# mLSTM chunk loop: half-array query/key and state matmuls on unpadded queries, float32r mask operands, and a new PSUM layout for scores, key transpose and inter-chunk products

A Trainium2 kernel in raw Bass, reviewed for correctness before it was run.

## The reference

~~~python
import jax, jax.numpy as jnp
from jax import lax
import numpy as np
D_MODEL = 1024
BATCH = 1
SEQ = 1024
DEPTH = 1
ATTN_HEADS = 16
ATTN_KV_HEADS = 4
ATTN_HEAD_DIM = 64
ATTN_GROUPS = ATTN_HEADS // ATTN_KV_HEADS
ATTN_WIDTH = ATTN_HEADS * ATTN_HEAD_DIM
ATTN_KV_WIDTH = ATTN_KV_HEADS * ATTN_HEAD_DIM
WINDOW = 128
ATTN_BLOCK = 128
MLSTM_HEADS = 8
MLSTM_QK_DIM = 64
MLSTM_V_DIM = 128
MLSTM_QK_WIDTH = MLSTM_HEADS * MLSTM_QK_DIM
MLSTM_V_WIDTH = MLSTM_HEADS * MLSTM_V_DIM
MLSTM_CHUNK = 64
CONV_WIDTH = 4
FORGET_BIAS_LO = 3.0
FORGET_BIAS_HI = 6.0
M_INIT = -1e30
RMS_EPS = 1e-6
SPLIT_SIZES = (ATTN_WIDTH, ATTN_KV_WIDTH, ATTN_KV_WIDTH, ATTN_WIDTH,
               MLSTM_QK_WIDTH, MLSTM_QK_WIDTH, MLSTM_V_WIDTH, MLSTM_HEADS, MLSTM_HEADS,
               MLSTM_V_WIDTH, MLSTM_V_WIDTH, D_MODEL, D_MODEL)
SPLIT_IDX = tuple(sum(SPLIT_SIZES[:i + 1]) for i in range(len(SPLIT_SIZES) - 1))
PROJ_WIDTH = sum(SPLIT_SIZES)
F_GATE_OFFSET = sum(SPLIT_SIZES[:8])
kernel_name = 'hybrid_swa_sink_mlstm_gated_merge'
def rms_norm(x, w):
    xf = x.astype(jnp.float32)
    y = xf * lax.rsqrt(jnp.mean(xf * xf, axis=-1, keepdims=True) + RMS_EPS)
    return (y * w.astype(jnp.float32)).astype(x.dtype)
def head_rms_norm(h, w):
    y = h * lax.rsqrt(jnp.mean(h * h, axis=-1, keepdims=True) + RMS_EPS)
    return y * w.astype(jnp.float32).reshape(MLSTM_HEADS, MLSTM_V_DIM)
def sliding_window_sink_attention(q, k, v, sinks):
    B, T = q.shape[0], q.shape[1]
    nb = T // ATTN_BLOCK
    qb = q.reshape(B, nb, ATTN_BLOCK, ATTN_KV_HEADS, ATTN_GROUPS, ATTN_HEAD_DIM)
    kb = k.reshape(B, nb, ATTN_BLOCK, ATTN_KV_HEADS, ATTN_HEAD_DIM)
    vb = v.reshape(B, nb, ATTN_BLOCK, ATTN_KV_HEADS, ATTN_HEAD_DIM)
    def with_prev(t):
        prev = jnp.concatenate([jnp.zeros_like(t[:, :1]), t[:, :-1]], axis=1)
        return jnp.concatenate([prev, t], axis=2)
    kw, vw = with_prev(kb), with_prev(vb)
    scores = jnp.einsum('bnqkgd,bnskd->bnkgqs', qb, kw).astype(jnp.float32) * (ATTN_HEAD_DIM ** -0.5)
    blk = jnp.arange(nb)[:, None] * ATTN_BLOCK
    q_pos = blk + jnp.arange(ATTN_BLOCK)[None, :]
    k_pos = blk - ATTN_BLOCK + jnp.arange(2 * ATTN_BLOCK)[None, :]
    rel = q_pos[:, :, None] - k_pos[:, None, :]
    allowed = (rel >= 0) & (rel < WINDOW) & (k_pos[:, None, :] >= 0)
    scores = jnp.where(allowed[None, :, None, None], scores, -jnp.inf)
    sink = sinks.astype(jnp.float32).reshape(ATTN_KV_HEADS, ATTN_GROUPS)[None, None, :, :, None, None]
    sink = jnp.broadcast_to(sink, scores.shape[:-1] + (1,))
    probs = jax.nn.softmax(jnp.concatenate([scores, sink], axis=-1), axis=-1)[..., :-1]
    out = jnp.einsum('bnkgqs,bnskd->bnqkgd', probs.astype(v.dtype), vw)
    return out.reshape(B, T, ATTN_WIDTH)
def causal_depthwise_conv(u, w, b):
    out = lax.conv_general_dilated(u, w[:, None, :], window_strides=(1,),
                                   padding=[(CONV_WIDTH - 1, 0)],
                                   dimension_numbers=('NWC', 'WIO', 'NWC'),
                                   feature_group_count=u.shape[-1])
    return out + b
def mlstm_chunkwise(q, k, v, i_pre, f_pre):
    B, T, H, dk = q.shape
    dv = v.shape[-1]
    nc = T // MLSTM_CHUNK
    def chunked(t):
        return jnp.moveaxis(t.reshape((B, nc, MLSTM_CHUNK) + t.shape[2:]), 3, 1)
    q = chunked(q) * (dk ** -0.5)
    k = chunked(k)
    v = chunked(v)
    ig = chunked(i_pre)
    logf = jax.nn.log_sigmoid(chunked(f_pre))
    b = jnp.cumsum(logf, axis=-1)
    causal = jnp.tril(jnp.ones((MLSTM_CHUNK, MLSTM_CHUNK), dtype=bool))
    log_d = jnp.where(causal, b[..., :, None] - b[..., None, :] + ig[..., None, :], -jnp.inf)
    g = b[..., -1]
    a = g[..., None] - b + ig
    m_loc = jnp.max(a, axis=-1)
    wts = jnp.exp(a - m_loc[..., None])
    c_loc = jnp.einsum('bhcl,bhclv,bhclk->bhcvk', wts, v, k)
    n_loc = jnp.einsum('bhcl,bhclk->bhck', wts, k)
    def step(carry, inp):
        c, n, m = carry
        g_c, m_l, c_l, n_l = inp
        m_new = jnp.maximum(g_c + m, m_l)
        s_prev = jnp.exp(g_c + m - m_new)
        s_loc = jnp.exp(m_l - m_new)
        c_new = s_prev[..., None, None] * c + s_loc[..., None, None] * c_l
        n_new = s_prev[..., None] * n + s_loc[..., None] * n_l
        return (c_new, n_new, m_new), (c, n, m)
    init = (jnp.zeros((B, H, dv, dk), q.dtype), jnp.zeros((B, H, dk), q.dtype),
            jnp.full((B, H), M_INIT, q.dtype))
    xs = (jnp.moveaxis(g, 2, 0), jnp.moveaxis(m_loc, 2, 0),
          jnp.moveaxis(c_loc, 2, 0), jnp.moveaxis(n_loc, 2, 0))
    _, (c_prev, n_prev, m_prev) = lax.scan(step, init, xs)
    c_prev = jnp.moveaxis(c_prev, 0, 2)
    n_prev = jnp.moveaxis(n_prev, 0, 2)
    m_prev = jnp.moveaxis(m_prev, 0, 2)
    m_inter = b + m_prev[..., None]
    m_row = jnp.maximum(m_inter, jnp.max(log_d, axis=-1))
    s = jnp.einsum('bhclk,bhcsk->bhcls', q, k) * jnp.exp(log_d - m_row[..., None])
    inter = jnp.exp(m_inter - m_row)
    num = jnp.einsum('bhcls,bhcsv->bhclv', s, v) + inter[..., None] * jnp.einsum('bhcvk,bhclk->bhclv', c_prev, q)
    den = jnp.sum(s, axis=-1) + inter * jnp.einsum('bhck,bhclk->bhcl', n_prev, q)
    h = num / jnp.maximum(jnp.abs(den), jnp.exp(-m_row))[..., None]
    return jnp.moveaxis(h, 1, 3).reshape(B, T, H, dv)
def hybrid_layer(x, norm_w, w_in, b_in, attn_sinks, conv_w, conv_b, mlstm_norm_w,
                 w_branch_attn, w_branch_mlstm, w_out):
    B, T, _ = x.shape
    f32 = jnp.float32
    h = rms_norm(x, norm_w)
    proj = jnp.einsum('btd,de->bte', h, w_in) + b_in
    (a_q, a_k, a_v, a_z, m_q, m_k, m_v, m_i, m_f, m_o, m_z,
     g_attn, g_mlstm) = jnp.split(proj, SPLIT_IDX, axis=-1)
    attn = sliding_window_sink_attention(a_q.reshape(B, T, ATTN_HEADS, ATTN_HEAD_DIM),
                                         a_k.reshape(B, T, ATTN_KV_HEADS, ATTN_HEAD_DIM),
                                         a_v.reshape(B, T, ATTN_KV_HEADS, ATTN_HEAD_DIM),
                                         attn_sinks)
    branch_a = jnp.einsum('bte,ed->btd', attn * jax.nn.silu(a_z), w_branch_attn)
    qk = jax.nn.silu(causal_depthwise_conv(jnp.concatenate([m_q, m_k], axis=-1), conv_w, conv_b))
    mq, mk = jnp.split(qk, 2, axis=-1)
    h_tilde = mlstm_chunkwise(mq.reshape(B, T, MLSTM_HEADS, MLSTM_QK_DIM).astype(f32),
                              mk.reshape(B, T, MLSTM_HEADS, MLSTM_QK_DIM).astype(f32),
                              m_v.reshape(B, T, MLSTM_HEADS, MLSTM_V_DIM).astype(f32),
                              m_i.astype(f32), m_f.astype(f32))
    h_m = head_rms_norm(h_tilde, mlstm_norm_w).reshape(B, T, MLSTM_V_WIDTH).astype(x.dtype)
    h_m = jax.nn.sigmoid(m_o) * h_m * jax.nn.silu(m_z)
    branch_m = jnp.einsum('bte,ed->btd', h_m, w_branch_mlstm)
    merged = jax.nn.sigmoid(g_attn) * branch_a + jax.nn.sigmoid(g_mlstm) * branch_m
    return x + jnp.einsum('btd,de->bte', merged, w_out)
def setup_inputs(seed: int = 0) -> dict:
    key = jax.random.key(seed)
    ks = jax.random.split(key, 12)
    nrm = jax.random.normal
    x = nrm(ks[0], (BATCH, SEQ, D_MODEL), jnp.float32)
    norm_w = 1.0 + 0.02 * nrm(ks[1], (DEPTH, D_MODEL), jnp.float32)
    w_in = nrm(ks[2], (DEPTH, D_MODEL, PROJ_WIDTH), jnp.float32) * (D_MODEL ** -0.5)
    b_in = 0.01 * nrm(ks[3], (DEPTH, PROJ_WIDTH), jnp.float32)
    b_in = b_in.at[:, F_GATE_OFFSET:F_GATE_OFFSET + MLSTM_HEADS].add(
        jnp.linspace(FORGET_BIAS_LO, FORGET_BIAS_HI, MLSTM_HEADS, dtype=jnp.float32))
    attn_sinks = 0.5 * nrm(ks[4], (DEPTH, ATTN_HEADS), jnp.float32)
    conv_w = nrm(ks[5], (DEPTH, CONV_WIDTH, 2 * MLSTM_QK_WIDTH), jnp.float32) * (CONV_WIDTH ** -0.5)
    conv_b = 0.01 * nrm(ks[6], (DEPTH, 2 * MLSTM_QK_WIDTH), jnp.float32)
    mlstm_norm_w = 1.0 + 0.02 * nrm(ks[7], (DEPTH, MLSTM_V_WIDTH), jnp.float32)
    w_branch_attn = nrm(ks[8], (DEPTH, ATTN_WIDTH, D_MODEL), jnp.float32) * (ATTN_WIDTH ** -0.5)
    w_branch_mlstm = nrm(ks[9], (DEPTH, MLSTM_V_WIDTH, D_MODEL), jnp.float32) * (MLSTM_V_WIDTH ** -0.5)
    w_out = nrm(ks[10], (DEPTH, D_MODEL, D_MODEL), jnp.float32) * (D_MODEL ** -0.5)
    final_norm_w = 1.0 + 0.02 * nrm(ks[11], (D_MODEL,), jnp.float32)
    return {'x': x, 'norm_w': norm_w, 'w_in': w_in, 'b_in': b_in, 'attn_sinks': attn_sinks,
            'conv_w': conv_w, 'conv_b': conv_b, 'mlstm_norm_w': mlstm_norm_w,
            'w_branch_attn': w_branch_attn, 'w_branch_mlstm': w_branch_mlstm,
            'w_out': w_out, 'final_norm_w': final_norm_w}
def reference(x, norm_w, w_in, b_in, attn_sinks, conv_w, conv_b, mlstm_norm_w,
              w_branch_attn, w_branch_mlstm, w_out, final_norm_w):
    for layer in range(DEPTH):
        x = hybrid_layer(x, norm_w[layer], w_in[layer], b_in[layer], attn_sinks[layer],
                         conv_w[layer], conv_b[layer], mlstm_norm_w[layer],
                         w_branch_attn[layer], w_branch_mlstm[layer], w_out[layer])
    return rms_norm(x, final_norm_w)
_drawn_inputs = setup_inputs
def setup_inputs(seed=0):
    import zlib
    import numpy as np
    out = dict(_drawn_inputs(seed))
    spreads = {}
    factors = {'norm_w': 6.757,
     'attn_sinks': 200.0,
     'conv_b': 64.0,
     'mlstm_norm_w': 110.849,
     'final_norm_w': 22.621}
    for name, (base, spread) in spreads.items():
        noise = np.random.default_rng([zlib.crc32(name.encode()), seed]).standard_normal(out[name].shape)
        drawn = base * np.exp(spread * noise) if base else spread * noise
        out[name] = __import__('jax').numpy.asarray(drawn.astype(out[name].dtype))
    for name, factor in factors.items():
        out[name] = (out[name] * factor).astype(out[name].dtype)
    return out
~~~

## The kernel before

This version passed the check below.

Parts that the change does not touch are left out, as marked.

~~~python
import concourse.bass as bass
from concourse import mybir
from contextlib import ExitStack
F32 = mybir.dt.float32
F32R = mybir.dt.float32r
BF16 = mybir.dt.bfloat16
I8 = mybir.dt.int8
ALU = mybir.AluOpType
ACT = mybir.ActivationFunctionType
AXX = mybir.AxisListType.X
ds = bass.ds
P = 128
D = 1024
T = 1024
KT = D // P
NB = T // P
HEADS, KV, HD = 16, 4, 64
GR = HEADS // KV
MH, MK, MV = 8, 64, 128
PAIRS = MH // 2
EPS = 1e-6
NEG = -1e30
BANK = 512
Q0, K0, V0, Z0 = 0, 1024, 1280, 1536
MQ0, MK0, MV0, MI0, MF0, MO0, MZ0, GA0, GM0 = 2560, 3072, 3584, 4608, 4616, 4624, 5648, 6672, 7696
R_Q, R_K, R_V, R_Z, R_MQ, R_MK, R_MV, R_O, R_MZ, R_GA, R_GM = 0, 8, 10, 12, 20, 24, 28, 36, 44, 52, 60
R_NORM, R_MNORM, R_CONVW, R_CONVB, ROWS = 68, 76, 84, 116, 124
S1, S2, S3, S4, S5 = 0, 5, 29, 37, 77
S6 = 85
GATES = 1
TERMS = 3
MMS = 2 * KT * TERMS
COPIED = 5
# ... lines 34 to 44 left out
        body(i)
def build(nc, x, norm_w, w_in, b_in, sinks, conv_w, conv_b, mnorm_w, wba, wbm, w_out, fnorm_w, out):
    ctx = ExitStack()
    with ctx:
        def sb(name, shape, dt=F32, stack=None):
            return (stack or ctx).enter_context(nc.sbuf_tensor(name, shape, dt))
        def sem(name):
            return ctx.enter_context(nc.semaphore(name))
        hT_hi = sb("hT_hi", [P, KT, T], F32R)
        hT_lo = sb("hT_lo", [P, KT, T], F32R)
        w_raw = sb("w_raw", [P, 2, KT, P])
        w_hi = [sb(f"w_hi{s}", [P, KT, P], F32R) for s in range(2)]
        w_lo = [sb(f"w_lo{s}", [P, KT, P], F32R) for s in range(2)]
        ev = [sb(f"ev{s}", [P, T]) for s in range(2)]
        ident = sb("ident", [P, P])
        ident_b = sb("ident_b", [P, P], BF16)
        par = sb("par", [P, ROWS])
        par_half = sb("par_half", [P, ROWS])
        from_prev = sb("from_prev", [P, P], I8)
        cur_T = sb("cur_T", [P, P])
        prev_T = sb("prev_T", [P, P])
        causal = sb("causal", [P, P], BF16)
        ones_r = sb("ones_r", [40, P], F32R)
        head_col = sb("head_col", [40, MH])
        pair_mask = sb("pair_mask", [MH, PAIRS, NB])
        decay_rows = sb("decay_rows", [MH, PAIRS, NB])
        decay_tab = sb("decay_tab", [P, PAIRS, NB])
        gate_bias = sb("gate_bias", [40, 1])
        sink_tab = sb("sink_tab", [P, HEADS])
        zero_col = sb("zero_col", [P, 1])
        neg_col = sb("neg_col", [P, 1])
        sumsq = sb("sumsq", [P, 2 * NB])
        rstd = sb("rstd", [P, 2 * NB])
        m_before = sb("m_before", [MH, NB])
        decay = sb("decay", [MH, NB])
        row_max = sb("row_max", [P, GR])
        neg_max = sb("neg_max", [P, GR])
# ... lines 82 to 96 left out
        (gate_T, c_split), (th0,) = aliased([
            [("gate_T", [P, NB, 4, MH]), ("c_split", [40, T])],
            [("th0", [P, T])]])
        ctx.enter_context(nc.sbuf_tensor("hold_gates", [P, 5, 2 * P], F32))
        (xs,), gt, (U,), (wo_hi,) = aliased([
            [("xs", [P, NB, T])],
            [(f"gt{i}", [P, T]) for i in range(7)] + [("gt_r", [P, T], F32R)],
            [("U", [P, KT, T])],
            [("wo_hi", [P, KT, T], F32R)]])
        ctx.enter_context(nc.sbuf_tensor("hold_u", [P, KT, T], F32))
        att, (u_hi, u_lo), ml, (merged, wo_lo, th1), (_, wo_raw) = aliased([
            [("k_dup", [P, KV, T]), ("v_tok", [P, NB, KV * HD]), ("k_hi", [P, T], F32R), ("k_lo", [P, T], F32R), ("v_head", [P, NB, HD]),
             ("q_split", [P, GR, T], F32R), ("silu_z", [P, 2, T]),
             ("probs0", [P, GR, P]), ("probs1", [P, GR, P]), ("pT_cur", [P, GR, P]), ("pT_prev", [P, GR, P])],
            [("u_hi", [P, KT, T], F32R), ("u_lo", [P, KT, T], F32R)],
            [("raw_q", [P, T + 3]), ("raw_k", [P, T + 3]), ("mq_pad", [P, 2, T]), ("mk_T", [P, T]),
             ("v1", [P, NB, 2, MV + 1]), ("h_tok", [P, NB, 2, MV + 1]), ("gates", [P, 2, T]), ("z_buf", [P, T]),
             ("tanh_buf", [P, T]), ("dmat", [P, 2, P]), ("s_T", [P, 2, P]), ("inter", [P, 2, MV + 1]),
             ("k_w", [P, 2, MK]), ("state", [P, MV + 1]), ("c_heads", [40, 2, T], F32R), ("junk", [P, MV])],
            [("merged", [P, KT, T]), ("wo_lo", [P, KT, T], F32R), ("th1", [P, T])],
            [("under_merged", [P, KT, T]), ("wo_raw", [P, KT, T])]])
        k_dup, v_tok, k_hi, k_lo, v_head, q_split, silu_z, probs0, probs1, pT_cur, pT_prev = att
        probs = [probs0, probs1]
        param_rows = pT_prev[:, 0, :]
        ones8 = pT_cur[0:MH, 0, :]
        parity_sel = pT_cur[0:MH, 1, :]
        (raw_q, raw_k, mq_pad, mk_T, v1, h_tok, gates, z_buf, tanh_buf, dmat, s_T, inter, k_w, state,
         c_heads, junk) = ml
        g_i, g_f, g_t1, g_t2, g_t3, g_t4, g_t5 = gt[:7]
        c_hi = gt[7]
        ps = ctx.enter_context(nc.psum_tensor("ps", [P, 8, BANK], F32))
        BANKS = [[0, 2, 4, 5, 6, 7, 1, 3], [4, 5, 1, 3, 6, 7, 4, 5]]
        FRESH = 6
        X = [4, 5, 6, 7]
        def dense_ps(t):
            return ps[:, 2 * slot(t):2 * slot(t) + 2, :].rearrange("p b n -> p (b n)")
        scr_a = nc.dram_tensor("branch_a_scratch", [KT, P, T], F32).ap()
        scr_g = nc.dram_tensor("tanh_gm_scratch", [KT, P, T], F32).ap()
        params_in = sem("params_in")
        bias_in = sem("bias_in")
        x_in = [sem(f"x_in{t}") for t in range(NB)]
        gate_slot_clear = sem("gate_slot_clear")
        w_in_sem = [sem(f"w_landed{s}") for s in range(2)]
        w_split = sem("w_split")
        tile_done = sem("tile_done")
        tile_out = sem("tile_out")
        consts_made = sem("consts_made")
        params_T = sem("params_T")
        params_ready = sem("params_ready")
        x_sumsq = sem("x_sumsq")
# ... lines 147 to 242 left out
        def _(sp):
            for t in range(4):
                sp.dma_start(xs[:, t, :], x_rows[:, t, :]).then_inc(x_in[t], 16)
            for row, src in ((R_Q, b_in[0:MI0]), (R_O, b_in[MO0:GM0 + D]), (R_NORM, norm_w),
                             (R_MNORM, mnorm_w), (R_CONVB, conv_b)):
                rows = src.shape[0] // P
                sp.dma_start(param_rows[row:row + rows, :], src.rearrange("(r n) -> r n", n=P)).then_inc(params_in, 16)
            sp.dma_start(param_rows[R_CONVW:R_CONVW + 32, :],
                          conv_w.rearrange("j (r n) -> (j r) n", n=P)).then_inc(params_in, 16)
# ... lines 252 to 283 left out
            def branch_m_step(i):
# ... lines 285 to 292 left out
                for j in range(2):
                    if later(i):
                        sp.wait_ge(wo_split, used[j])
                    sp.wait_ge(gm_out[j], stored)
                    sp.dma_start(th_gm[j][:], scr_g[ds(rows[j], 1)].rearrange("a p n -> p (a n)")).then_inc(th_in[j], 16)
                    row = ds(rows[j], 1)
                    sp.dma_start(merged[:, row, :], scr_a[row].rearrange("a p n -> p a n")).then_inc(merged_in[j], 16)
# ... lines 300 to 330 left out
            for s in range(2):
# ... lines 332 to 334 left out
                sp.wait_ge(branch_a_out[s], 16 * (KT // 2))
        @block.gpsimd
        def _(pool):
            gate_raw = w_raw[:, slot(GATES), :, 0:P // 2]
            nc.gpsimd.memset(sumsq[:], 0.0)
            nc.gpsimd.memset(gate_raw, 0.0).then_inc(gate_slot_clear, 1)
            def triangle(dst, inside, outside, base, free_step, chan):
                nc.gpsimd.memset(dst, inside)
                pool.drain()
                nc.gpsimd.affine_select(out=dst, in_=dst, compare_op=ALU.is_ge, fill=outside, base=base,
                                        pattern=[[free_step, P]], channel_multiplier=chan)
            nc.gpsimd.memset(ident[:], 0.0)
            nc.gpsimd.memset(zero_col[:], 0.0)
            nc.gpsimd.memset(neg_col[:], NEG)
            pool.drain()
            nc.gpsimd.affine_select(out=ident[:], in_=ident[:], compare_op=ALU.not_equal, fill=1.0, base=0,
                                    pattern=[[-1, P]], channel_multiplier=1)
            triangle(from_prev[:], 1.0, 0.0, -1, 1, -1)
            triangle(cur_T[:], 1.0, 0.0, 0, 1, -1)
            triangle(prev_T[:], 1.0, 0.0, -1, -1, 1)
            triangle(causal[:], 0.0, NEG, 0, 1, -1)
            nc.gpsimd.tensor_copy(ident_b[:], ident[:])
            nc.gpsimd.memset(ones_r[:].bitcast(F32), 1.0)
            nc.gpsimd.memset(ones8, 1.0)
            nc.gpsimd.memset(head_col[:], 0.0)
            nc.gpsimd.memset(parity_sel, 0.0)
            nc.gpsimd.memset(pair_mask[:], 1.0)
            pool.drain()
            for first in (0, 32):
                nc.gpsimd.affine_select(out=head_col[:], in_=head_col[:], compare_op=ALU.not_equal, fill=1.0,
                                        base=-first, pattern=[[-1, MH]], channel_multiplier=1)
                pool.drain()
            for q in range(PAIRS):
                v = parity_sel.rearrange("h (r m) -> h r m", r=2)
                nc.gpsimd.affine_select(out=v, in_=v, compare_op=ALU.not_equal, fill=1.0, base=-2 * q,
                                        pattern=[[-1, 2], [0, MK]], channel_multiplier=1)
                pool.drain()
            nc.gpsimd.affine_select(out=pair_mask[:], in_=pair_mask[:], compare_op=ALU.is_ge, fill=0.0, base=0,
                                    pattern=[[-2, PAIRS], [0, NB]], channel_multiplier=1)
            pool.drain()
            nc.gpsimd.affine_select(out=pair_mask[:], in_=pair_mask[:], compare_op=ALU.is_ge, fill=0.0, base=1,
                                    pattern=[[2, PAIRS], [0, NB]], channel_multiplier=-1).then_inc(consts_made, 1)
            def split(src, hi, lo):
                nc.gpsimd.tensor_tensor(hi, src, zero_col[:].to_broadcast(list(src.shape)), ALU.add)
                pool.drain()
                nc.gpsimd.tensor_tensor(lo, src, hi.bitcast(F32), ALU.subtract).then_inc(w_split, 1)
            def landed(t):
                return 16 * (t // 2 + 1) + (16 if t >= GATES and slot(t) == slot(GATES) else 0)
            def flat(a):
                return a.rearrange("p k n -> p (k n)")
            def split_tiles(first, i, per):
                for j in range(per):
                    s, t = slot(first + j), first + per * i + j
                    pool.wait_ge(w_in_sem[s], landed(first + j) + 8 * per * i)
                    until(pool, tile_done, t - 1)
                    if isinstance(t, int) and t == GATES:
# ... lines 391 to 400 left out
        def _(pe):
            def dense(t, s, lo, hi, rhs_hi=hT_hi, rhs_lo=hT_lo, gate=None, halves=False, half_way=None):
                for m in range(lo, hi):
# ... lines 404 to 414 left out
                    if half_way is not None and m == MMS // 2 - 1:
                        mm.then_inc(half_way, 1)
                if hi == MMS:
                    mm.then_inc(tile_done, 1)
            gate_from = 0
            pe.wait_ge(consts_made, 1)
            pe.wait_ge(params_in, 16 * 6)
            nc.tensor.transpose(ps[:, X[3], 0:ROWS], param_rows[0:ROWS, :], ident[0:ROWS, 0:ROWS]).then_inc(params_T, 1)
            def turn(t, k):
                banks = BANKS[t // 4]
                mm = nc.tensor.transpose(ps[:, banks[k], (t % 4) * P:(t % 4 + 1) * P],
                                         xs[:, t, k * P:(k + 1) * P], ident[:])
                if t % 4 == 3:
                    mm.then_inc(x_turned, 1)
            def turn_tile(t, features):
                pe.wait_ge(x_norm, t + 1)
# ... lines 431 to 438 left out
            def gate_tile(b, lo, hi):
# ... lines 440 to 445 left out
                if b == 1 and hi == 2 * KT:
                    mm.then_inc(tile_done, 1)
            dense(0, 0, 0, MMS // 2, gate=hT_lo_ready)
            gate_tile(0, 0, 6)
# ... lines 450 to 474 left out
            def turn_attention_v(n):
                pe.wait_ge(tile_out, 4 + n)
                for c in range(NB):
                    mm = nc.tensor.transpose(ps[:, X[2 * n + c // 4], (c % 4) * P:(c % 4 + 1) * P],
                                             ev[1 - n][:, c * P:(c + 1) * P], ident[:])
                mm.then_inc(v_turned, 1)
            turn_attention_v(0)
            def scores(n):
# ... lines 483 to 489 left out
            def attention_step(g):
# ... lines 491 to 507 left out
                for n in range(NB + 2):
# ... lines 509 to 520 left out
                    if n >= 2:
# ... lines 522 to 527 left out
                        for r in range(2):
                            o = ps[64 * r:64 * r + 64, X[3], 0:2 * P]
                            mm = nc.tensor.matmul(o, v_head[:, m, :], pT_cur[:, r:GR:2, :], start=True, stop=(m == 0))
                            if m:
                                mm = nc.tensor.matmul(o, v_head[:, m - 1, :], pT_prev[:, r:GR:2, :], start=False, stop=True)
                        mm.then_inc(pv_done, 1)
                    if 1 <= n <= NB:
                        pe.wait_ge(probs_ready, NB * g + n)
                        for h in range(GR):
                            mm = nc.tensor.transpose(ps[:, X[2], h * P:(h + 1) * P], probs[(n - 1) % 2][:, h, :], ident[:])
                        mm.then_inc(probs_turned, 1)
                    if n <= NB:
                        more(lead + (4 * MMS - lead - tail) * (n + 1) // (NB + 1))
# ... lines 541 to 548 left out
            def mlstm_step(p):
# ... lines 550 to 560 left out
                def turn_v(j):
                    pe.wait_ge(tile_out, t0 + 3 + j)
                    for c in range(NB):
                        mm = nc.tensor.transpose(ps[:, X[2 * j + c // 4], (c % 4) * P:(c % 4 + 1) * P],
                                                 ev[j][:, c * P:(c + 1) * P], ident[:])
                    mm.then_inc(m_v_turned, 1)
                if later(p):
                    pe.wait_ge(u_ready, KV + p)
                turn_v(0)
                more(12)
                turn_v(1)
                more(24)
                pe.wait_ge(m_qk, 2 * (p + 1))
                pe.wait_ge(m_tabs, p + 1)
                pe.wait_ge(m_v_ready, 2 * (p + 1))
                each = (5 * MMS - 24) // (2 * NB)
                for c in range(NB):
                    tok = slice(c * P, (c + 1) * P)
                    if c:
                        pe.wait_ge(m_inter, 7 * p + c - 1) if c > 1 else None
                        pe.wait_ge(m_decay, 8 * p + c)
                        pe.wait_ge(m_state, 8 * p + c)
                    nc.tensor.matmul(ps[:, X[0], 0:2 * P], ones_r[:], c_heads[:, :, tok], start=True, stop=False)
                    nc.tensor.matmul(ps[:, X[0], 0:2 * P], ident_b[:],
                                     causal[:].unsqueeze(1).to_broadcast([P, 2, P]), start=False, stop=True)
                    nc.tensor.matmul(ps[:, X[1], 0:2 * P], mk_T[:, tok], mq_pad[:, :, tok], start=True, stop=True)
                    mm = nc.tensor.transpose(ps[:, X[1], 2 * P:3 * P], mk_T[:, tok], ident[:])
                    if c:
                        for j in range(2):
                            mm = nc.tensor.matmul(ps[:, X[3], j * (MV + 1):(j + 1) * (MV + 1)], mq_pad[:, j, tok],
                                                  state[:], start=True, stop=True)
                    mm.then_inc(m_scores, 1)
                    more(24 + each * (2 * c + 1))
                    pe.wait_ge(m_sT, 8 * p + c + 1)
                    for j in range(2):
                        mm = nc.tensor.matmul(ps[:, X[2], j * (MV + 1):(j + 1) * (MV + 1)], s_T[:, j, :], v1[:, c, j, :],
                                              start=True, stop=True)
                    if c < NB - 1:
                        for j in range(2):
                            mm = nc.tensor.matmul(ps[64 * j:64 * j + 64, X[2], 2 * (MV + 1):3 * (MV + 1)], k_w[:, j, :],
                                                  v1[:, c, j, :], start=True, stop=True)
                    mm.then_inc(m_prod, 1)
                    more(24 + each * (2 * c + 2))
                more(6 * MMS - 14)
                pe.wait_ge(m_h, p + 1)
                for j in range(2):
                    for c in range(NB):
                        mm = nc.tensor.transpose(ps[:, X[2 * j + c // 4], (c % 4) * P:(c % 4 + 1) * P],
                                                 h_tok[:, c, j, 0:MV], ident[:])
                mm.then_inc(m_h_turned, 1)
                more(6 * MMS)
            looped(pe, PAIRS, mlstm_step)
            gate_from = KT
            def branch_m_step(i):
                dense(S5 + 2 * i, 1, 0, MMS, gate=u_split, halves=True)
                dense(S5 + 1 + 2 * i, 0, 0, MMS)
            looped(pe, KT // 2, branch_m_step)
            pe.wait_ge(wo_split, KT)
            def out_step(i):
                for j in range(2):
# ... lines 621 to 629 left out
                    for b in range(2):
                        o = ps[:, 2 * s + b, :]
                        part = slice(b * BANK, (b + 1) * BANK)
                        for lo, hi in orders:
# ... lines 634 to 640 left out
                            for k in range(lo, hi):
                                mm = nc.tensor.matmul(o, mt_lo[j][:, k, :], wo_hi[:, k, part], start=False, stop=(k == KT - 1))
                        mm.then_inc(half_done if b == 0 else tile_done, 1)
            looped(pe, NB // 2, out_step)
        @block.scalar
        def _(act):
            A = nc.scalar.activation
# ... lines 648 to 654 left out
            def squares_and_roots(half):
                for t in range(4 * half, 4 * half + 4):
# ... lines 657 to 659 left out
                    if t == 2:
                        act.wait_ge(params_T, 1)
                        A(par[:], ps[:, X[3], 0:ROWS], ACT.Copy)
                        A(par_half[:], ps[:, X[3], 0:ROWS], ACT.Copy, scale=0.5).then_inc(params_ready, 1)
                root(4 * half + 3)
            def high_parts(half):
# ... lines 666 to 706 left out
            def gate_tables():
                act.wait_ge(g_turned, 1)
                for b in range(2):
                    for c in range(4):
                        A(gate_T[:, 4 * b + c],
                          ps[:, X[b], c * P:(c + 1) * P].rearrange("p (q h) -> p q h", h=32)[:, :, 0:MH], ACT.Copy)
                A(decay_tab[:].rearrange("p a b -> p (a b)"), ps[:, X[2], 0:PAIRS * NB], ACT.Copy).then_inc(g_ready, 1)
            def ga_tile(g, j):
                act.wait_ge(tile_done, S2 + 5 + j + 6 * g)
# ... lines 716 to 720 left out
            def attention_step(g):
# ... lines 722 to 724 left out
                for j in range(2):
                    act.wait_ge(tile_done, t0 + 1 + j)
                    for r in range(2):
                        rows = slice(64 * r, 64 * r + 64)
                        A(q_split[0:64, 2 * j + r, :], dense_ps(S2 + j)[rows, :], ACT.Identity,
                          bias=par[rows, ds(R_Q + j + 2 * g, 1)]).then_inc(q_hi_ready, 1)
                    act.wait_ge(q_split_ready, GR * g + 2 * j + 2)
                    act.sem_inc(tile_out, 1)
# ... lines 733 to 745 left out
                for n in range(NB + 2):
                    if n < NB:
                        pr = probs[n % 2]
                        act.wait_ge(scores_done, NB * g + n + 1)
                        if n >= 2:
                            act.wait_ge(probs_turned, NB * g + n - 1)
                        A(pr[:], both_blocks[:, :, 1, :], ACT.Copy).then_inc(cur_copied, 1)
                        act.wait_ge(max_ready, NB * g + n + 1)
                        for h in range(GR):
# ... lines 755 to 757 left out
                    if 2 <= n < COPIED + 2:
                        m = n - 2
                        act.wait_ge(pv_done, NB * g + m + 1)
                        A(U[:, ds(2 * g, 2), m * P:(m + 1) * P], ps[:, X[3], 0:2 * P].rearrange("p (j n) -> p j n", j=2),
                          ACT.Copy).then_inc(attn_ready, 1)
                    if n in (2, 5):
                        z_tile(n // 3)
# ... lines 765 to 769 left out
            for k in range(KT):
                if k % 2 == 0:
                    act.wait_ge(u_ready, k // 2 + 1)
                A(u_hi[:, k, :], U[:, k, :], ACT.Copy).then_inc(u_hi_ready, 1)
            ga_tile(KV - 1, 1)
            def branch_a_step(i):
# ... lines 776 to 794 left out
            def mlstm_step(p):
# ... lines 796 to 802 left out
                if later(p):
                    act.wait_ge(mz_used, 2 * p)
                A(tanh_buf[:], z_buf[:], ACT.Tanh, scale=0.5).then_inc(m_tanh, 1)
                def v_tile(j):
                    act.wait_ge(tile_done, t0 + 3 + j)
# ... lines 808 to 814 left out
                act.wait_ge(m_qk, 2 * p + 1)
                A(tanh_buf[:], mk_T[:], ACT.Tanh, scale=0.5).then_inc(m_tanh, 1)
                v_tile(1)
                def o_tile(j):
# ... lines 819 to 823 left out
                def z_tile(j):
# ... lines 825 to 827 left out
                    else:
                        act.wait_ge(mz_used, 2 * p + 1)
                    A(z_buf[:], dense_ps(S4 + j), ACT.Identity, bias=par[:, ds(R_MZ + j + 2 * p, 1)]).then_inc(tile_out, 1)
                    act.drain()
                    A(tanh_buf[:], z_buf[:], ACT.Tanh, scale=0.5).then_inc(mz_tanh, 1)
                def sum_squares(c):
                    act.drain()
                    act.wait_ge(m_den, 8 * p + c + 1)
                    for j in range(2):
                        if j:
                            act.drain()
                        ins = A(junk[:], h_tok[:, c, j, 0:MV], ACT.Square, scale=den_inv[:, c, j:j + 1],
                                accum_out=sumsq[:, 2 * c + j:2 * c + j + 1])
                    return ins
                for c in range(NB):
                    act.wait_ge(m_scores, 8 * p + c + 1)
                    if c >= 1:
                        act.wait_ge(m_sT, 8 * p + c)
                    for j in range(2):
                        ins = A(dmat[:, j, :], ps[:, X[0], j * P:(j + 1) * P], ACT.Exp, bias=tok_gate[:, c, 0, j:j + 1])
                    ins.then_inc(m_decay, 1)
                    if c:
                        act.wait_ge(m_state, 8 * p + c)
                        for j in range(2):
                            ins = A(inter[:, j, :], ps[:, X[3], j * (MV + 1):(j + 1) * (MV + 1)], ACT.Copy,
                                    scale=tok_gate[:, c, 1, j:j + 1])
                        ins.then_inc(m_inter, 1)
                        sum_squares(c - 1)
                    if c == 1:
                        o_tile(0)
                    if c == 3:
                        o_tile(1)
                    if c == 5:
                        z_tile(0)
                    if c == 7:
                        z_tile(1)
                gm_tile(p, 0)
                sum_squares(NB - 1).then_inc(m_sumsq, 1)
                act.wait_ge(m_var, p + 1)
                A(rstd[:], rstd[:], ACT.Sqrt).then_inc(m_root, 1)
            looped(act, PAIRS, mlstm_step)
            for half in range(2):
                if half == 0:
                    act.wait_ge(h_half_used, PAIRS)
                else:
                    act.wait_ge(tile_done, S5)
                part = slice(half * BANK, (half + 1) * BANK)
                for k in range(KT):
                    if half == 0 and k % 2 == 0:
                        act.wait_ge(u_ready, KV + k // 2 + 1)
                    A(hT_hi[:, k, part], U[:, k, part], ACT.Copy).then_inc(u_hi_ready, 1)
            gm_tile(PAIRS - 1, 1)
            act.wait_ge(u_split, 3 * KT)
            def branch_m_step(i):
                for j in range(2):
# ... lines 883 to 887 left out
                    row = ds(2 * i + j, 1)
                    A(wo_hi[:, row, :], wo_raw[:, row, :], ACT.Copy).then_inc(wo_hi_ready, 1)
                    if last:
                        act.wait_ge(merged_ready, KT - 1)
                        act.wait_ge(tile_done, S6 - 1)
                        A(mt_hi[0][:, 0:KT - 1, :], merged[:, 0:KT - 1, 0:P], ACT.Copy).then_inc(mt_hi_ready, 1)
            branch_m_step(0)
            with act.Fori(1, KT // 2 - 1) as i:
                branch_m_step(i)
            branch_m_step(KT // 2 - 1)
            act.wait_ge(merged_ready, KT)
            A(mt_hi[0][:, KT - 1:KT, :], merged[:, KT - 1:KT, 0:P], ACT.Copy).then_inc(mt_hi_ready, 1)
            act.wait_ge(tile_done, S6)
            def token_tile(n, j):
                A(mt_hi[j], merged[:, :, ds(P * n, P)], ACT.Copy).then_inc(mt_hi_ready, 1)
            token_tile(1, 1)
            act.wait_ge(branch_m, KT)
# ... lines 905 to 924 left out
        def _(dve):
            V = nc.vector
            def variance(t):
                dve.wait_ge(x_sumsq, t + 1)
                V.tensor_scalar(rstd[:, t:t + 1], sumsq[:, t:t + 1], 1.0 / D, EPS, ALU.mult, ALU.add).then_inc(x_var, 1)
            def normalised(t):
                dve.wait_ge(x_root, t + 1)
# ... lines 932 to 949 left out
            V.tensor_tensor(i_, i_, dense_ps(GATES)[64:72, :], ALU.add)
            V.tensor_tensor(f_, f_, dense_ps(GATES)[96:104, :], ALU.add).then_inc(g_sum, 1)
            dve.drain()
            dve.wait_ge(g_log, 1)
# ... lines 954 to 969 left out
            V.tensor_tensor(chunks(logf), chunks(g_t4[0:8, :]),
                            chunks(b_)[:, :, P - 1:P].to_broadcast([MH, NB, P]), ALU.add).then_inc(g_rows, 1)
            V.tensor_copy(c_hi[0:8, :], b_)
            dve.drain()
# ... lines 974 to 981 left out
            def attention_step(g):
# ... lines 983 to 989 left out
                for h in range(GR):
# ... lines 991 to 993 left out
                    V.scalar_tensor_tensor(q_split[64:128, h, :], dense_ps(S2 + j)[rows, :], par[rows, ds(R_Q + j + 2 * g, 1)],
                                           q_split[0:64, h, :].bitcast(F32), ALU.add, ALU.subtract).then_inc(q_split_ready, 1)
                def combine(n):
                    pr = probs[n % 2]
# ... lines 998 to 1061 left out
            dve.drain()
            for k in range(KT):
                dve.wait_ge(u_hi_ready, k + 1)
                V.tensor_tensor(u_lo[:, k, :], U[:, k, :], u_hi[:, k, :].bitcast(F32), ALU.subtract).then_inc(u_split, 1)
            def branch_a_step(i):
                for j in range(2):
                    dve.wait_ge(ga_in[j], 16 * (i + 1))
                    dve.wait_ge(tile_done, S3 + 1 + j + 2 * i)
                    V.scalar_tensor_tensor(ev[j][:], ev[j][:], 1.0, dense_ps(S3 + j), ALU.add, ALU.mult)\
                        .then_inc(branch_a, 1)
            looped(dve, KT // 2, branch_a_step)
            dve.wait_ge(tile_done, S4)
            V.memset(v1[:, :, :, MV:MV + 1], 1.0)
            for raw in (raw_q, raw_k):
                V.memset(raw[:, 0:3], 0.0)
            for r in range(2):
                V.memset(mq_pad[64 * (1 - r):64 * (1 - r) + 64, r, :], 0.0)
            def mlstm_step(p):
                t0 = S4 + 10 * p
                dve.drain()
                dve.wait_ge(tile_out, t0 + 1)
                V.tensor_copy(tok_gate[:], gate_T[:, :, :, ds(2 * p, 2)])
                V.tensor_copy(pair_decay[:], decay_tab[:, ds(p, 1), :].rearrange("p a c -> p (a c)"))
                V.tensor_copy(pair_norm[:], par[:, ds(R_MNORM + 2 * p, 2)])
                for j in range(2):
                    V.tensor_scalar(c_heads[:, j, :], c_split[:], head_col[:, ds(2 * p + j, 1)], None, ALU.mult)
                dve.drain()
                V.tensor_scalar(tok_gate[:, :, 1, :], tok_gate[:, :, 1, :], 0.5 * MK ** -0.5, None, ALU.mult)
                V.tensor_scalar(pair_norm[:], pair_norm[:], 0.25, None, ALU.mult).then_inc(m_tabs, 1)
                for j, (raw, dst) in enumerate(((raw_q, z_buf), (raw_k, mk_T))):
                    dve.wait_ge(tile_out, t0 + 1 + j)
                    tap = lambda n: par[:, ds(R_CONVW + 8 * n + 4 * j + p, 1)]
                    V.tensor_scalar(dst[:], raw[:, 3:T + 3], tap(3), par[:, ds(R_CONVB + 4 * j + p, 1)], ALU.mult, ALU.add)
                    for n in range(3):
                        dve.drain()
                        ins = V.scalar_tensor_tensor(dst[:], raw[:, n:T + n], tap(n), dst[:], ALU.mult, ALU.add)
                    ins.then_inc(m_conv, 1)
                    dve.wait_ge(m_tanh, 2 * p + j + 1)
                    if j == 0:
                        for r in range(2):
                            rows = slice(64 * r, 64 * r + 64)
                            ins = V.scalar_tensor_tensor(mq_pad[rows, r, :], tanh_buf[rows, :], 1.0, z_buf[rows, :],
                                                         ALU.add, ALU.mult)
                    else:
                        ins = V.scalar_tensor_tensor(mk_T[:], tanh_buf[:], 1.0, mk_T[:], ALU.add, ALU.mult)
                    ins.then_inc(m_qk, 1)
                for j in range(2):
                    dve.wait_ge(m_v_turned, 2 * p + j + 1)
                    for b in range(2):
                        ins = V.tensor_copy(v1[:, 4 * b:4 * b + 4, j, 0:MV],
                                            ps[:, X[2 * j + b], :].rearrange("p (c n) -> p c n", n=P))
                    ins.then_inc(m_v_ready, 1)
                def z_part(j):
                    dve.wait_ge(mz_tanh, 2 * p + j + 1)
                    V.scalar_tensor_tensor(gates[:, j, :], gates[:, j, :], 1.0, z_buf[:], ALU.add, ALU.mult)
                    dve.drain()
                    V.scalar_tensor_tensor(gates[:, j, :], tanh_buf[:], 1.0, gates[:, j, :], ALU.add, ALU.mult)\
                        .then_inc(mz_used, 1)
                for c in range(NB):
                    dve.wait_ge(m_decay, 8 * p + c + 1)
                    for j in range(2):
                        V.scalar_tensor_tensor(s_T[:, j, :], ps[:, X[1], j * P:(j + 1) * P], 0.25 * MK ** -0.5,
                                               dmat[:, j, :], ALU.mult, ALU.mult)
                    for j in range(2):
                        ins = V.tensor_scalar(k_w[:, j, :], ps[:, X[1], 2 * P + MK * j:2 * P + MK * (j + 1)],
                                              tok_gate[:, c, 2, j:j + 1], 0.5, ALU.mult, ALU.mult)
                    ins.then_inc(m_sT, 1)
                    dve.wait_ge(m_prod, 8 * p + c + 1)
                    num = ps[:, X[2], 0:2 * (MV + 1)]
                    h_c = h_tok[:, c].rearrange("p j n -> p (j n)")
                    new = ps[:, X[2], 2 * (MV + 1):3 * (MV + 1)]
                    if c == 0:
                        V.tensor_copy(h_c, num)
                        V.tensor_copy(state[:], new).then_inc(m_state, 1)
                    else:
                        if c < NB - 1:
                            V.scalar_tensor_tensor(state[:], state[:], pair_decay[:, c:c + 1], new, ALU.mult, ALU.add)
                        dve.wait_ge(m_inter, 7 * p + c)
                        V.tensor_tensor(h_c, num, inter[:].rearrange("p j n -> p (j n)"), ALU.add).then_inc(m_state, 1)
                    dve.drain()
                    d = h_tok[:, c, :, MV]
                    V.scalar_tensor_tensor(den[:], d, -1.0, d, ALU.mult, ALU.max)
                    dve.drain()
# ... lines 1145 to 1150 left out
                dve.wait_ge(m_sumsq, p + 1)
                V.tensor_scalar(rstd[:], sumsq[:], 1.0 / MV, EPS, ALU.mult, ALU.add).then_inc(m_var, 1)
                dve.wait_ge(m_root, p + 1)
                V.reciprocal(rstd[:], rstd[:])
# ... lines 1155 to 1157 left out
                hv = h_tok[:].rearrange("p c j n -> p (c j) n")[:, :, 0:MV]
                V.tensor_tensor(hv, hv, rstd[:].unsqueeze(2).to_broadcast([P, 2 * NB, MV]), ALU.mult).then_inc(m_h, 1)
                dve.wait_ge(m_h_turned, p + 1)
                for j in range(2):
# ... lines 1162 to 1219 left out
            def out_step(i):
                for j in range(2):
# ... lines 1222 to 1224 left out
                    for half in range(2):
# ... lines 1226 to 1230 left out
                        V.scalar_tensor_tensor(ev[j][:, part], dense_ps(S6 + j)[:, part], 0.5, th_gm[j][:, part],
                                               ALU.mult, ALU.add).then_inc(res_ready, 1)
                    r = rstd[:, j:j + 1]
                    dve.wait_ge(res_sumsq, 4 * i + 2 * j + 2)
                    V.tensor_tensor(r, sumsq[:, 2 * j:2 * j + 1], sumsq[:, 2 * j + 1:2 * j + 2], ALU.add)
                    dve.drain()
                    V.tensor_scalar(r, r, 1.0 / D, EPS, ALU.mult, ALU.add).then_inc(res_var, 1)
                    if not (isinstance(i, int) and i == NB // 2 - 1):
                        token_tile(2 * (i + 1) + j, j)
# ... lines 1240 to 1250 left out
def kernel(x, norm_w, w_in, b_in, attn_sinks, conv_w, conv_b, mlstm_norm_w, w_branch_attn, w_branch_mlstm,
# ... lines 1252 to 1261 left out
    for name, a in ins.items():
        a = np.ascontiguousarray(a)
        arrays[f"in_{name}"] = a
        args.append(nc.dram_tensor(f"in_{name}", a.shape, mybir.dt.from_np(a.dtype), kind="ExternalInput").ap())
    args.append(nc.dram_tensor("out", (T, D), F32, kind="ExternalOutput").ap())
# ... lines 1267 to 1270 left out
~~~

## The change

The change drops the zero-padded query buffer `mq_pad` and keeps the two heads of a pair stacked in `mq_T`, as `mk_T` already does. Each head's query/key product and query/state product then contracts only its own 64 partitions. The two heads therefore use different row halves of the PE array and write to different PSUM banks, so they can overlap. The causal mask and its identity become float32r, so both matmuls of the log-decay group share one dtype, and the two padding memsets disappear.

~~~diff
--- before.py
+++ after.py
@@ -56,15 +56,16 @@
         w_hi = [sb(f"w_hi{s}", [P, KT, P], F32R) for s in range(2)]
         w_lo = [sb(f"w_lo{s}", [P, KT, P], F32R) for s in range(2)]
         ev = [sb(f"ev{s}", [P, T]) for s in range(2)]
         ident = sb("ident", [P, P])
-        ident_b = sb("ident_b", [P, P], BF16)
+        ident_r = sb("ident_r", [P, P], F32R)
         par = sb("par", [P, ROWS])
         par_half = sb("par_half", [P, ROWS])
         from_prev = sb("from_prev", [P, P], I8)
         cur_T = sb("cur_T", [P, P])
         prev_T = sb("prev_T", [P, P])
-        causal = sb("causal", [P, P], BF16)
+        causal = sb("causal", [P, P], F32R)
+        causal_f = sb("causal_f", [P, P])
         ones_r = sb("ones_r", [40, P], F32R)
         head_col = sb("head_col", [40, MH])
         pair_mask = sb("pair_mask", [MH, PAIRS, NB])
         decay_rows = sb("decay_rows", [MH, PAIRS, NB])
@@ -108,9 +109,9 @@
             [("k_dup", [P, KV, T]), ("v_tok", [P, NB, KV * HD]), ("k_hi", [P, T], F32R), ("k_lo", [P, T], F32R), ("v_head", [P, NB, HD]),
              ("q_split", [P, GR, T], F32R), ("silu_z", [P, 2, T]),
              ("probs0", [P, GR, P]), ("probs1", [P, GR, P]), ("pT_cur", [P, GR, P]), ("pT_prev", [P, GR, P])],
             [("u_hi", [P, KT, T], F32R), ("u_lo", [P, KT, T], F32R)],
-            [("raw_q", [P, T + 3]), ("raw_k", [P, T + 3]), ("mq_pad", [P, 2, T]), ("mk_T", [P, T]),
+            [("raw_q", [P, T + 3]), ("raw_k", [P, T + 3]), ("mq_T", [P, T]), ("mk_T", [P, T]),
              ("v1", [P, NB, 2, MV + 1]), ("h_tok", [P, NB, 2, MV + 1]), ("gates", [P, 2, T]), ("z_buf", [P, T]),
              ("tanh_buf", [P, T]), ("dmat", [P, 2, P]), ("s_T", [P, 2, P]), ("inter", [P, 2, MV + 1]),
              ("k_w", [P, 2, MK]), ("state", [P, MV + 1]), ("c_heads", [40, 2, T], F32R), ("junk", [P, MV])],
             [("merged", [P, KT, T]), ("wo_lo", [P, KT, T], F32R), ("th1", [P, T])],
@@ -119,16 +120,18 @@
         probs = [probs0, probs1]
         param_rows = pT_prev[:, 0, :]
         ones8 = pT_cur[0:MH, 0, :]
         parity_sel = pT_cur[0:MH, 1, :]
-        (raw_q, raw_k, mq_pad, mk_T, v1, h_tok, gates, z_buf, tanh_buf, dmat, s_T, inter, k_w, state,
+        (raw_q, raw_k, mq_T, mk_T, v1, h_tok, gates, z_buf, tanh_buf, dmat, s_T, inter, k_w, state,
          c_heads, junk) = ml
         g_i, g_f, g_t1, g_t2, g_t3, g_t4, g_t5 = gt[:7]
         c_hi = gt[7]
         ps = ctx.enter_context(nc.psum_tensor("ps", [P, 8, BANK], F32))
         BANKS = [[0, 2, 4, 5, 6, 7, 1, 3], [4, 5, 1, 3, 6, 7, 4, 5]]
         FRESH = 6
         X = [4, 5, 6, 7]
+        qk_ps = [ps[:, X[1], 0:P], ps[:, X[0], 2 * P:3 * P]]
+        inter_ps = [ps[:, X[3], 0:MV + 1], ps[:, X[1], 2 * P:2 * P + MV + 1]]
         def dense_ps(t):
             return ps[:, 2 * slot(t):2 * slot(t) + 2, :].rearrange("p b n -> p (b n)")
         scr_a = nc.dram_tensor("branch_a_scratch", [KT, P, T], F32).ap()
         scr_g = nc.dram_tensor("tanh_gm_scratch", [KT, P, T], F32).ap()
@@ -351,10 +354,12 @@
                                     pattern=[[-1, P]], channel_multiplier=1)
             triangle(from_prev[:], 1.0, 0.0, -1, 1, -1)
             triangle(cur_T[:], 1.0, 0.0, 0, 1, -1)
             triangle(prev_T[:], 1.0, 0.0, -1, -1, 1)
-            triangle(causal[:], 0.0, NEG, 0, 1, -1)
-            nc.gpsimd.tensor_copy(ident_b[:], ident[:])
+            triangle(causal_f[:], 0.0, NEG, 0, 1, -1)
+            pool.drain()
+            nc.gpsimd.tensor_copy(causal[:], causal_f[:])
+            nc.gpsimd.tensor_copy(ident_r[:], ident[:])
             nc.gpsimd.memset(ones_r[:].bitcast(F32), 1.0)
             nc.gpsimd.memset(ones8, 1.0)
             nc.gpsimd.memset(head_col[:], 0.0)
             nc.gpsimd.memset(parity_sel, 0.0)
@@ -580,16 +585,18 @@
                         pe.wait_ge(m_inter, 7 * p + c - 1) if c > 1 else None
                         pe.wait_ge(m_decay, 8 * p + c)
                         pe.wait_ge(m_state, 8 * p + c)
                     nc.tensor.matmul(ps[:, X[0], 0:2 * P], ones_r[:], c_heads[:, :, tok], start=True, stop=False)
-                    nc.tensor.matmul(ps[:, X[0], 0:2 * P], ident_b[:],
+                    nc.tensor.matmul(ps[:, X[0], 0:2 * P], ident_r[:],
                                      causal[:].unsqueeze(1).to_broadcast([P, 2, P]), start=False, stop=True)
-                    nc.tensor.matmul(ps[:, X[1], 0:2 * P], mk_T[:, tok], mq_pad[:, :, tok], start=True, stop=True)
-                    mm = nc.tensor.transpose(ps[:, X[1], 2 * P:3 * P], mk_T[:, tok], ident[:])
+                    for j in range(2):
+                        rows = slice(64 * j, 64 * j + 64)
+                        nc.tensor.matmul(qk_ps[j], mk_T[rows, tok], mq_T[rows, tok], start=True, stop=True)
                     if c:
                         for j in range(2):
-                            mm = nc.tensor.matmul(ps[:, X[3], j * (MV + 1):(j + 1) * (MV + 1)], mq_pad[:, j, tok],
-                                                  state[:], start=True, stop=True)
+                            rows = slice(64 * j, 64 * j + 64)
+                            nc.tensor.matmul(inter_ps[j], mq_T[rows, tok], state[rows, :], start=True, stop=True)
+                    mm = nc.tensor.transpose(ps[:, X[1], P:2 * P], mk_T[:, tok], ident[:])
                     mm.then_inc(m_scores, 1)
                     more(24 + each * (2 * c + 1))
                     pe.wait_ge(m_sT, 8 * p + c + 1)
                     for j in range(2):
@@ -848,9 +855,9 @@
                     ins.then_inc(m_decay, 1)
                     if c:
                         act.wait_ge(m_state, 8 * p + c)
                         for j in range(2):
-                            ins = A(inter[:, j, :], ps[:, X[3], j * (MV + 1):(j + 1) * (MV + 1)], ACT.Copy,
+                            ins = A(inter[:, j, :], inter_ps[j], ACT.Copy,
                                     scale=tok_gate[:, c, 1, j:j + 1])
                         ins.then_inc(m_inter, 1)
                         sum_squares(c - 1)
                     if c == 1:
@@ -1073,10 +1080,8 @@
             dve.wait_ge(tile_done, S4)
             V.memset(v1[:, :, :, MV:MV + 1], 1.0)
             for raw in (raw_q, raw_k):
                 V.memset(raw[:, 0:3], 0.0)
-            for r in range(2):
-                V.memset(mq_pad[64 * (1 - r):64 * (1 - r) + 64, r, :], 0.0)
             def mlstm_step(p):
                 t0 = S4 + 10 * p
                 dve.drain()
                 dve.wait_ge(tile_out, t0 + 1)
@@ -1097,12 +1102,9 @@
                         ins = V.scalar_tensor_tensor(dst[:], raw[:, n:T + n], tap(n), dst[:], ALU.mult, ALU.add)
                     ins.then_inc(m_conv, 1)
                     dve.wait_ge(m_tanh, 2 * p + j + 1)
                     if j == 0:
-                        for r in range(2):
-                            rows = slice(64 * r, 64 * r + 64)
-                            ins = V.scalar_tensor_tensor(mq_pad[rows, r, :], tanh_buf[rows, :], 1.0, z_buf[rows, :],
-                                                         ALU.add, ALU.mult)
+                        ins = V.scalar_tensor_tensor(mq_T[:], tanh_buf[:], 1.0, z_buf[:], ALU.add, ALU.mult)
                     else:
                         ins = V.scalar_tensor_tensor(mk_T[:], tanh_buf[:], 1.0, mk_T[:], ALU.add, ALU.mult)
                     ins.then_inc(m_qk, 1)
                 for j in range(2):
@@ -1119,12 +1121,12 @@
                         .then_inc(mz_used, 1)
                 for c in range(NB):
                     dve.wait_ge(m_decay, 8 * p + c + 1)
                     for j in range(2):
-                        V.scalar_tensor_tensor(s_T[:, j, :], ps[:, X[1], j * P:(j + 1) * P], 0.25 * MK ** -0.5,
+                        V.scalar_tensor_tensor(s_T[:, j, :], qk_ps[j], 0.25 * MK ** -0.5,
                                                dmat[:, j, :], ALU.mult, ALU.mult)
                     for j in range(2):
-                        ins = V.tensor_scalar(k_w[:, j, :], ps[:, X[1], 2 * P + MK * j:2 * P + MK * (j + 1)],
+                        ins = V.tensor_scalar(k_w[:, j, :], ps[:, X[1], P + MK * j:P + MK * (j + 1)],
                                               tok_gate[:, c, 2, j:j + 1], 0.5, ALU.mult, ALU.mult)
                     ins.then_inc(m_sT, 1)
                     dve.wait_ge(m_prod, 8 * p + c + 1)
                     num = ps[:, X[2], 0:2 * (MV + 1)]
~~~

## The check

The check is the build for the chip, then a run in the instruction-level simulator with its race detector on. The run must end, and the outputs must be finite and agree with the reference within bounds. The ways it can end:

A. it passes
B. a data race: two accesses to the same memory (SBUF, PSUM or DRAM) that nothing orders, a PSUM bank conflict among them
C. a semaphore race: a wait that different increments can meet, or an increment or clear that is not ordered with a wait and can change what the wait sees
D. deadlock or hang: instructions wait on each other for ever, whether the build finds the cycle, the simulator stops, or the run times out
E. NaN or inf turns up in an output or on the way
F. wrong values: finite, but they differ from the reference by more than the check allows
G. a read of memory that was never written or still holds another tile's data, or an access out of bounds
H. the build refuses the kernel: no space, an operand or instruction that the hardware rules do not allow, or a check of the builder such as low-precision accumulation
I. the chip stops the program with an error

## The review, before the run

**PSUM map per chunk.** `X = [4, 5, 6, 7]`.
- Bank 4 holds the log-decay at columns 0:256 and `qk_ps[1]` at 256:384.
- Bank 5 holds `qk_ps[0]` at 0:128, the key transpose at 128:256 and `inter_ps[1]` at 256:385.
- Bank 6 holds the products, and bank 7 holds `inter_ps[0]` at 0:129.

No columns overlap and every output stays inside 512. The `k_w` read moved to `P + MK * j`, which matches the transpose.

**Accumulation bits.** The log-decay group closes with `stop=True` before `qk_ps[1]` starts in bank 4. The other outputs are single matmuls, so a `start=True` clear in banks 4 or 5 loses nothing.

**PE rewriting the banks.** In chunk c the PE waits `m_decay` 8p+c, `m_state` 8p+c and, for c > 1, `m_inter` 7p+c-1. It also waited `m_sT` in the previous chunk. Together these cover ACT's Exp reads, DVE's `s_T` and `k_w` reads, and ACT's `inter` reads. At the end of a pair, DVE waits `m_inter` 7p+7 before `m_h`, so the head transposes are safe. `m_scores` sits on the transpose, now the last PE instruction for c > 0 as well.

**Bank 4, ACT against DVE.** DVE reads `qk_ps[1]` only after `m_decay` 8p+c+1, which is attached to the second Exp. This pair is ordered.

**Bank 5, ACT against DVE.** This place deserves the least trust.
- After the Exps, ACT waits only `m_state` 8p+c, which is the previous chunk's DVE work. It then copies `inter_ps[0]` from bank 7 and `inter_ps[1]` from bank 5.
- DVE is released by the same chunk's `m_decay`. It reads `qk_ps[0]` from bank 5, `qk_ps[1]` from bank 4, then both `k_w` slices from bank 5.
- DVE waits `m_inter` only after `m_prod`, and ACT waits this chunk's `m_sT` only at the next chunk. Nothing orders ACT's bank 5 read against DVE's three.

The skill's PSUM page says two engines on one bank and quadrant collide even at different columns, and even when both only read. All accesses here span 128 partitions.

With the skill's cycle formulas, ACT's first copy takes about (172+129)/1.2 = 250 ns and its second runs from about 250 to 500 ns. DVE's first `s_T` takes about (120+128)/0.96 = 258 ns plus semaphore latency, so the windows touch. Before the change, ACT read `inter` only from bank 7 and DVE read only bank 5. The open question is whether the detector reports read against read.

**Row tiles.** Operands start at partitions 0 and 64 with 64 rows, which is legal. Adjacent matmuls of different halves go to banks 5/4 and 7/5. `qk_ps[0]` and `inter_ps[1]` share bank 5, but `qk_ps[1]` occupies the second half's rows between them.

**Operand values.** `mk_T` and `mq_T` stack the two heads in 64-row halves, and `state` rows 64j match the `new` output slices. Dropping the zero halves leaves the sums unchanged. `mq_T` is fully written by one instruction, and `m_qk` still rises twice per pair.

**Constants.** `causal_f` is drained before the copy, and `ident` was finished earlier. More drains precede `consts_made`, which the PE waits on. One, zero and about -1e30 survive float32r, and Exp of the masked entries is 0.

**Space.** The constants add 1024 bytes per partition. The 4096 saved in the mLSTM group does not help, because the `merged` group (69632 bytes) sets that region's size. The visible total is about 206 KiB of 208, so it is tight but probably fits.

**Alias shift.** `mk_T` through `junk` move down 4096 bytes. `gates` starts at 32960, still past `merged`, so `merged` overlaps the same buffers as before. The hidden `wo_raw` load guards are unverified.

Chances: A 33%, B 53%, C 1%, D 1%, E 1%, F 3%, G 1%, H 6%, I 1%.

Forecast: B

## The result

The version failed with a data race.

~~~text
PsumBankConflict: PSUM bank conflict (core 0): PE WRITE(ps) and the earlier PE WRITE(ps) both use PSUM bank 4, partitions 0-31, and nothing orders them: the earlier instruction is PE instruction #2587 and engine PE is only synchronized with PE instructions through #2574. PSUM collision: two Tensor Engine matmuls from different row tiles (stationary operands at SBUF partitions 0 and 64, tiling mode 64x128) write the same PSUM bank quadrant (partitions 0-127 and 0-127) without ordering. The PE array runs different row tiles of one tiling mode concurrently; on trn2 this is NRT error 1004 (PSUM_COLLISION) at 4 or more fp32 columns per matmul and silently wrong sums at 1-2 columns. Order the two with a semaphore wait, or put them on different banks. (neuron-cc's scheduler fences such pairs, in a pass concourse does not run; Tile serializes the accesses to each PSUM bank.)
Prior Instruction I-2705 :  PE Matmult wait:S[m_v_ready]>=2 out=[dt.float32@ps_set+2048:[[4096, 128], [1, 256]]] in=[dt.float32r@c_heads_set:[[2048, 40], [1024, 2], [1, 128]], dt.float32r@ones_r_set:[[128, 40], [1, 128]]] start_tensor_calc=True stop_tensor_calc=False tile_size=(64, 128) tile_position=(0, 0) 
Current Instruction I-2708 :  PE Matmult out=[dt.float32@ps_set+2304:[[4096, 128], [1, 128]]] in=[dt.float32@mq_T_set+65536:[[1024, 64], [1, 128]], dt.float32@mk_T_set+65536:[[1024, 64], [1, 128]]] start_tensor_calc=True stop_tensor_calc=True tile_size=(64, 128) tile_position=(64, 0) 
~~~

## The repair

A later version passed the same check. Against the failing version:

~~~diff
--- before.py
+++ after.py
@@ -123,20 +123,20 @@
         parity_sel = pT_cur[0:MH, 1, :]
         (raw_q, raw_k, mq_T, mk_T, v1, h_tok, gates, z_buf, tanh_buf, dmat, s_T, inter, k_w, state,
          c_heads, junk) = ml
         g_i, g_f, g_t1, g_t2, g_t3, g_t4, g_t5 = gt[:7]
         c_hi = gt[7]
         ps = ctx.enter_context(nc.psum_tensor("ps", [P, 8, BANK], F32))
         BANKS = [[0, 2, 4, 5, 6, 7, 1, 3], [4, 5, 1, 3, 6, 7, 4, 5]]
         FRESH = 6
         X = [4, 5, 6, 7]
-        qk_ps = [ps[:, X[1], 0:P], ps[:, X[0], 2 * P:3 * P]]
-        inter_ps = [ps[:, X[3], 0:MV + 1], ps[:, X[1], 2 * P:2 * P + MV + 1]]
+        qk_ps = [ps[:, X[1], 0:P], ps[:, X[2], 0:P]]
+        inter_ps = [ps[:, X[0], 2 * P:2 * P + MV + 1], ps[:, X[3], 0:MV + 1]]
         def dense_ps(t):
             return ps[:, 2 * slot(t):2 * slot(t) + 2, :].rearrange("p b n -> p (b n)")
         scr_a = nc.dram_tensor("branch_a_scratch", [KT, P, T], F32).ap()
         scr_g = nc.dram_tensor("tanh_gm_scratch", [KT, P, T], F32).ap()
         params_in = sem("params_in")
         bias_in = sem("bias_in")
         x_in = [sem(f"x_in{t}") for t in range(NB)]
         gate_slot_clear = sem("gate_slot_clear")
         w_in_sem = [sem(f"w_landed{s}") for s in range(2)]
~~~

## Why

**The fault.** Two matmuls on different row halves of the PE array write PSUM bank 4 with no wait between them.

The earlier writer opens the log-decay group:

`nc.tensor.matmul(ps[:, X[0], 0:2 * P], ones_r[:], c_heads[:, :, tok], start=True, stop=False)`

`ones_r` is declared `[40, P]`, so this matmul contracts 40 partitions starting at partition 0. The tool shows it as `tile_size=(64, 128) tile_position=(0, 0)`. The line is old, but it was already a row-tiled matmul.

The later writer is new:

`nc.tensor.matmul(qk_ps[j], mk_T[rows, tok], mq_T[rows, tok], start=True, stop=True)`

With j = 1 its operands start at partition 64, and the tool shows `tile_size=(64, 128) tile_position=(64, 0)`. The new table places `qk_ps[1]` at `ps[:, X[0], 2 * P:3 * P]`.

**The numbers.** `X[0]` is 4 and `BANK` is 512.
- The earlier output offset, 2048, is bank 4, column 0, 256 columns wide.
- The later offset, 2304, is bank 4, column 256, 128 columns wide.

The columns are disjoint, but the bank and partitions are the same. The operand offset 65536 is 64 rows of 1024 elements, hence partition 64 and token 0.

The earlier matmul carries `S[m_v_ready]>=2`, which is `2 * (p + 1)` at p = 0. That wait stands just before the chunk loop, so this is c = 0 of the first pair.

In code order, the full-array `ident_r` matmul and the j = 0 query/key matmul stand between the two, with no `pe.wait_ge`. Between different row tiles of one tiling mode in one bank quadrant the tool does not accept program order as ordering: PE is synchronized only through #2574, and the earlier writer is #2587.

**Why the old version passed.** `mq_pad` held 128 partitions, so its products used the whole array. None of the chunk loop's matmuls printed here read operands that start at partition 64.

**A second place of the same kind.** From c = 1, `qk_ps[0]` (rows 0–63) and `inter_ps[1]` (rows 64–127) both write bank 5 with no wait between them. The run stopped earlier, so whether the tool reports this pair is not run.

**The repair.** Only two lines change.
- `qk_ps[1]` moves to bank 6, which removes the reported pair.
- `inter_ps[1]` moves to bank 7, which separates the bank 5 pair.
- `inter_ps[0]` moves to bank 4, beside the `ones_r` matmul, which uses the same lower row tile.

Bank 4 now receives lower-half and full-array matmuls. Bank 5 gets lower-half matmuls and the full transpose. Bank 6 gets upper-half matmuls and the full products, and bank 7 gets upper-half matmuls from the chunk loop. No bank receives both halves within the chunk.

This cures the conflict rather than hiding it, because the writers from the two row halves no longer share a bank; no wait was added or removed.

The new reuse of bank 6 is covered by existing waits. The products overwrite `qk_ps[1]` after `pe.wait_ge(m_sT, 8 * p + c + 1)`. The next chunk's `qk_ps[1]` overwrites the products after `pe.wait_ge(m_state, 8 * p + c)`.

**Lines that play no part.** The repair leaves untouched the float32r `causal` and `ident_r`, `causal_f`, the GpSimd copies, the removed memsets and the moved key transpose.

**Not settled.** In the failing version, ACT's read of `inter_ps[1]` and DVE's reads of `qk_ps[0]` and `k_w` also shared bank 5 unordered. The repair separates them: ACT reads banks 4 and 7, DVE reads 5 and 6 in that stretch. No run shows whether the detector would have reported them.

## On a chip

Possibly: the Trainium skill's page "PSUM — Partial Sum Buffer" says that two row tiles of one tiling mode writing one bank and quadrant raise error 1004 at four or more columns, and these matmuls write 256 and 128. The reported pair has a full-array matmul between its members, and nothing shown settles whether the two would overlap in time on the chip. The bank 5 pair has no full-array matmul between its members, but its overlap is not shown either.

## The review in hindsight

The letter was right, but the named cause was not the one reported. The review put its weight on ACT and DVE reading bank 5, which the run neither confirms nor refutes.

It handled the real fault under "Row tiles": "Adjacent matmuls of different halves go to banks 5/4 and 7/5." That sentence is true but falls short twice. It covers only neighbouring matmuls, and the paragraph names only the new half-height matmuls as row tiles. `ones_r = sb("ones_r", [40, P], F32R)` shows a 40-partition operand at partition 0, and `qk_ps[1]` shares its bank `X[0]`. The "Accumulation bits" paragraph looked at that very sharing, but only for cleared bits.

The next sentence, "`qk_ps[0]` and `inter_ps[1]` share bank 5, but `qk_ps[1]` occupies the second half's rows between them", assumed without support that a matmul in between orders the pair. The skill's PSUM page says that different row tiles cannot access one bank at the same time and that software must synchronise them. Listing every PE writer of banks 4 and 5 with its start partition and row count would have exposed both pairs before any run.

## What to carry to other kernels

When a change splits a matmul's contraction into partition halves, list for each PSUM bank every PE writer with its operand start partition and row count, including old matmuls with short contractions. Two writers from different row tiles of one tiling mode to one bank quadrant need different banks, a semaphore wait or an explicit drain. Disjoint columns do not satisfy this detector, and here neither did a full-array matmul issued between the two.
